# A change to a kernel

A Trainium2 kernel in raw Bass. Each change is traced through the code before it is run; then its result is given, and at the end why.

## The inputs

From the reference program:

~~~python
D_MODEL = 1024
BATCH = 1
SEQ = 128
DEPTH = 2
DEC_BATCH = 1
DEC_SEQ = 512
PAST_LEN = 128
GRID_W = 64
EPS = 1e-6
Q_BLOCK = 128
DA_H = 4
DA_HD = 64
DA_W = DA_H * 2 * DA_HD
ROPE_BASE = 10000.0
SSM_H = 8
SSM_P = 64
SSM_G = 2
SSM_HG = SSM_H // SSM_G
SSM_N = 128
SSM_DI = SSM_H * SSM_P
SSM_CHUNK = 128
CONV_W = 5
CONV_CH = SSM_DI + 2 * SSM_G * SSM_N
NA_H = 8
NA_HD = 64
NA_W = NA_H * NA_HD
WIN_R = 8
WIN_C = 16
QB_C = 16
IN_SIZES = (DA_W, DA_W, DA_W, SSM_DI, CONV_CH, 2 * SSM_H, NA_W, NA_W, NA_W)
IN_W = 3 * DA_W + SSM_DI + CONV_CH + 2 * SSM_H + 3 * NA_W
N_EXPERTS = 32
TOP_K = 4
EXPERT_FF = 128
SHARED_FF = 256
ROUTE_SCALE = 2.5
kernel_name = "hybrid_diffusion_trunk_step"
~~~

The reference program's inputs, by name, type and shape:

~~~text
x_prompt: float32 [1, 128, 1024]
x_sample: float32 [1, 512, 1024]
c: float32 [1, 1024]
cache_da_k: float32 [1, 2, 4, 128, 2, 64]
cache_da_v: float32 [1, 2, 4, 128, 128]
cache_na_k: float32 [1, 2, 8, 128, 64]
cache_na_v: float32 [1, 2, 8, 128, 64]
state_ssm_f: float32 [1, 2, 8, 64, 128]
state_ssm_b: float32 [1, 2, 8, 64, 128]
c_ctx: float32 [1024]
w_ada: float32 [2, 1024, 6144]
b_ada: float32 [2, 6144]
g_pre1: float32 [2, 1024]
g_post1: float32 [2, 1024]
g_pre2: float32 [2, 1024]
g_post2: float32 [2, 1024]
w_in: float32 [2, 1024, 4624]
w_gate: float32 [2, 1024, 3072]
da_lambda: float32 [2, 4, 64]
da_subln: float32 [2, 128]
ssm_conv_w: float32 [2, 5, 1024]
ssm_conv_b: float32 [2, 1024]
ssm_dt_bias: float32 [2, 2, 8]
ssm_a_log: float32 [2, 2, 8]
ssm_d: float32 [2, 8]
ssm_norm: float32 [2, 512]
na_rpb: float32 [2, 8, 15, 31]
w_br_da: float32 [2, 512, 1024]
w_br_ssm: float32 [2, 512, 1024]
w_br_na: float32 [2, 512, 1024]
w_out: float32 [2, 1024, 1024]
w_router: float32 [2, 1024, 32]
b_router: float32 [2, 32]
w_e_gate: float32 [2, 32, 1024, 128]
w_e_up: float32 [2, 32, 1024, 128]
w_e_down: float32 [2, 32, 128, 1024]
w_s_gate: float32 [2, 1024, 256]
w_s_up: float32 [2, 1024, 256]
w_s_down: float32 [2, 256, 1024]
~~~

## The kernel

This version passes the check below. Parts that the changes do not touch are left out, as marked.

~~~python
import math
from contextlib import ExitStack
import concourse.bass as bass
import numpy as np
from concourse import mybir
F32 = mybir.dt.float32
ALU = mybir.AluOpType
ACT = mybir.ActivationFunctionType
AX = mybir.AxisListType
P = 128
D = 1024
KT = D // P
DEPTH = 2
CTX = 128
LAT = 512
TOK = CTX + LAT
TILES = TOK // P
PAST = 128
GRID_W = 64
ROWS = LAT // GRID_W
EPS = 1e-6
DA_H, DA_HD = 4, 64
NA_H, NA_HD = 8, 64
# ... lines 24 to 26 left out
WIN_R, WIN_C, QB_C = 8, 16, 16
NBLK = GRID_W // QB_C
# ... lines 29 to 64 left out
def full_count(L, i):
    return 16 * sum(parts_of(L, j) for j in range(i % SLOTS, i + 1, SLOTS))
def tok(t):
    return slice(t * P, (t + 1) * P)
def col0(j):
    return min(max(QB_C * j - WIN_C // 2, 0), GRID_W - WCOLS)
def shape_constants():
# ... lines 72 to 90 left out
    mask = np.zeros((P, NBLK, NKEY), np.float32)
    for q in range(P):
        for j in range(NBLK):
# ... lines 94 to 106 left out
        self.sem, self.n = sem, 0
# ... lines 108 to 113 left out
def spread(ap, axis, n):
    ap = ap.unsqueeze(axis)
    shape = list(ap.shape)
    shape[axis] = n
    return ap.broadcast_to(shape)
def reverse(ap, *axes):
    dims = [list(d) for d in ap.ap]
# ... lines 121 to 125 left out
def load_section(cx, sp, L, i, first=False):
# ... lines 127 to 133 left out
    def fm(src, a, b, dst):
        sp.dma_start(dst, src[bass.ds(L, 1), :, a:b].rearrange("l (p k) n -> p (l k) n", k=KT)).then_inc(
# ... lines 136 to 143 left out
    elif kind == "br":
        src = w[{"a": "w_br_da", "s": "w_br_ssm", "n": "w_br_na"}[which]]
        sp.dma_start(slot.rearrange("p (k n) -> p k n", k=4),
                     src[bass.ds(L, 1)].rearrange("l (k p) n -> p (l k) n", p=P)).then_inc(lay.ring_full[s], 16)
# ... lines 148 to 160 left out
def project_fm(cx, pe, wide, c, lat, ctx, hT=None, kt_n=KT):
# ... lines 162 to 171 left out
class AdaJob:
    def __init__(self, cx, name, L, which, banks, fold_bank, slot, tmp, row):
        self.cx, self.L, self.which, self.banks, self.fold_bank = cx, L, which, banks, fold_bank
        self.slot, self.tmp, self.row = slot, tmp, row
# ... lines 176 to 181 left out
    def gates_to(self, i):
        return sum(self.is_gate(j) for j in range(i))
    def stores_to(self, i):
        return 32 * sum(not self.is_gate(j) for j in range(i % 2, i, 2))
# ... lines 186 to 210 left out
    def taken(self, pe, n):
# ... lines 212 to 214 left out
    def take(self, act, i):
        if not 0 <= i < len(self.which):
            return
        act.wait_ge(self.mm, i + 1)
        if self.stores_to(i):
            act.wait_ge(self.stored[i % 2], self.stores_to(i))
        if i >= 2 and self.gates_to(i - 1):
            act.wait_ge(self.fold_mm, self.gates_to(i - 1))
        act.activation(self.tmp[:, i % 2, :], self.cx.ps[:, self.banks[i % len(self.banks)], :], ACT.Copy).then_inc(
            self.out, 1)
        self.load(act, i + 1)
        if not self.is_gate(i):
            act.wait_ge(self.out, i + 1)
            section, half = self.which[i] // 2, self.which[i] % 2
            to = self.cx.mod_parts[self.L, MOD_OF[section]].rearrange("(j g) d -> g j d", g=2)
            for g in range(2):
                act.dma_start(to[g, :, half * SEC:(half + 1) * SEC], self.tmp[g:P:32, i % 2, :]).then_inc(
                    self.stored[i % 2], 16)
# ... lines 233 to 244 left out
    def settle(self, act):
        for b in range(2):
            n = 32 * sum(not self.is_gate(j) for j in range(b, len(self.which), 2))
# ... lines 248 to 251 left out
class NoJob:
# ... lines 253 to 258 left out
    def taken(self, pe, n):
# ... lines 260 to 262 left out
    def take(self, act, i):
        pass
# ... lines 265 to 283 left out
def finish_mods(cx, dve, sub, mods):
    step = cx.vlink
# ... lines 286 to 288 left out
    step(dve, dve.tensor_tensor(cx.mod_shift[:, sub, :, :].rearrange("p k g -> p g k"), mods.sums[:, 0, :, :],
                                spread(mods.bias[:, 0, :], 1, 2), ALU.add))
    step(dve, dve.tensor_tensor(mods.sums[:, 1, :, :], mods.sums[:, 1, :, :], spread(mods.bias[:, 1, :], 1, 2),
                                ALU.add))
    return dve.scalar_tensor_tensor(out=cx.mod_scale[:, sub, :, :].rearrange("p k g -> p g k"),
                                    in0=mods.sums[:, 1, :, :], scalar=1.0, in1=spread(mods.gain, 1, 2),
# ... lines 295 to 302 left out
def finish_gate(cx, dve, gate, bias, gain):
    step = cx.vlink
    step(dve, dve.tensor_tensor(gate[:, :, :], gate[:, :, :], spread(bias, 1, 2), ALU.add))
    step(dve, dve.tensor_tensor(gate[:, :, :], gate[:, :, :], spread(gain, 1, 2), ALU.mult))
# ... lines 307 to 310 left out
def stage_first(nc, cx):
    w = cx.w
    L = 0
    with ExitStack() as st:
        def sb(name, shape):
            return st.enter_context(nc.sbuf_tensor(name, shape, F32))
# ... lines 317 to 322 left out
        sem = cx.sem
        ps = cx.ps
# ... lines 325 to 340 left out
        def _(pe):
# ... lines 342 to 360 left out
            for k in range(KT):
# ... lines 362 to 364 left out
                for t in range(TILES):
                    out = ps[:, 4 + k % 4, 0:P] if t == 0 else ps[:, k % 4, tok(t - 1)]
                    ins = pe.transpose(out, xn[:, t, k:D:KT], cx.ident)
                ins.then_inc(sem("xnT_ready"), 1)
        @block.scalar
        def _(act):
# ... lines 371 to 375 left out
            for t in range(TILES):
                act.activation(xn[:, t, :], x[:, t, :], ACT.Square, accum_out=ms[:, 0, t:t + 1]).then_inc(
# ... lines 378 to 390 left out
        def _(dve):
# ... lines 392 to 394 left out
            step(dve, dve.reciprocal(ms[:, 2, :], ms[:, 1, :]))
# ... lines 396 to 401 left out
            dve.tensor_tensor(cx.mod_shift[:, 0, :, :], turned[:, 0, :, :], spread(mods.bias[:, 0, :], 2, 2), ALU.add)
            step(dve, dve.tensor_tensor(cx.mod_scale[:, 0, :, :], turned[:, 1, :, :], spread(mods.bias[:, 1, :], 2, 2),
                                        ALU.add))
            dve.scalar_tensor_tensor(out=cx.mod_scale[:, 0, :, :], in0=cx.mod_scale[:, 0, :, :], scalar=1.0,
                                     in1=spread(mods.gain, 2, 2), op0=ALU.add, op1=ALU.mult).then_inc(
# ... lines 407 to 412 left out
def conv_tile(t):
    a = 2 if t == 0 else 4 + t * P
    return slice(a, a + P)
def stage_ssm(nc, cx, L):
    w = cx.w
    sem = cx.sem
    LE, GT, GE, LT, ONES = cx.le, cx.gt, cx.ge, cx.lt, cx.ones
    with ExitStack() as st:
        def sb(name, shape):
            return st.enter_context(nc.sbuf_tensor(f"{name}_{L}", shape, F32))
# ... lines 423 to 448 left out
        ps = cx.ps
# ... lines 450 to 485 left out
        def _(pe):
            pe.wait_ge(sem("ssm_conv_in"), 48)
            pe.transpose(ps[:, 7, 0:52], rows[:, :], cx.ident[0:52, 0:52]).then_inc(sem("cols_turned"), 1)
            def xb(m):
# ... lines 490 to 493 left out
                c = slice((m % 4) * P, (m % 4 + 1) * P)
# ... lines 495 to 524 left out
            def turn_xb(t):
# ... lines 526 to 528 left out
                for m in range(4):
                    pe.transpose(ps[:, t % 2, m * P:(m + 1) * P], cv[m][:, conv_tile(t)], cx.ident)
                for m in range(2):
                    ins = pe.transpose(ps[:, 2 + t % 2, m * P:(m + 1) * P], cv[4 + m][:, conv_tile(t)], cx.ident)
                ins.then_inc(sem("xs_turned"), 1)
            def turn_h0(d):
                pe.wait_ge(sem("h0_loaded"), 32)
                for m in range(4):
                    ins = pe.transpose(ps[:, d, m * P:(m + 1) * P], am[:, 4 * d + m, :], cx.ident)
# ... lines 538 to 546 left out
            def turn_final(n):
                pe.wait_ge(sem("ds_used"), n + 1)
                for m in range(4):
                    ins = pe.transpose(ps[:, 2 + n, m * P:(m + 1) * P], tmp[:, m * P:(m + 1) * P], cx.ident)
# ... lines 551 to 601 left out
            ada.taken(pe, 8)
# ... lines 603 to 665 left out
            for m in range(4):
# ... lines 667 to 669 left out
                for t in range(TILES):
                    out = ps[:, 2 + m % 2, 0:P] if t == 0 else ps[:, m % 2, tok(t - 1)]
                    ins = pe.transpose(out, xs[:, t, m * P:(m + 1) * P], cx.ident)
                ins.then_inc(sem("ossm_turned"), 1)
        @block.scalar
        def _(act):
# ... lines 676 to 703 left out
            ada.take(act, 0)
# ... lines 705 to 707 left out
            ada.take(act, 1)
# ... lines 709 to 711 left out
            ada.take(act, 2)
# ... lines 713 to 719 left out
            ada.take(act, 3)
# ... lines 721 to 725 left out
            ada.take(act, 4)
# ... lines 727 to 731 left out
            ada.take(act, 5)
            conv_silu(7)
            z_out(1)
            ada.take(act, 6)
# ... lines 736 to 738 left out
            ada.take(act, 7)
# ... lines 740 to 766 left out
            def squares(t):
# ... lines 768 to 770 left out
                for g in range(SSM_G):
                    act.activation(xdd[:, t % 2, g * 256:(g + 1) * 256], xs[:, t, g * 256:(g + 1) * 256],
                                   ACT.Square, accum_out=st2[:, 0, 2 * t + g:2 * t + g + 1]).then_inc(
# ... lines 774 to 799 left out
        def _(pool):
# ... lines 801 to 809 left out
            for n, (d, t, _) in enumerate([(0, 0, 0), (1, 0, 0)] + steps):
                if n >= 2:
                    pool.wait_ge(sem("ds_mm"), n - 1)
                pool.tensor_tensor(by_head(xdd[:, n % 2, :]), by_head(xs[:, t, :]), spread(xco[:, d, t, :], 2, SSM_P),
                                   ALU.mult).then_inc(sem("xdd_ready"), 1)
            pool.wait_ge(sem("h0_turned"), 2)
            def triangle(n):
# ... lines 817 to 819 left out
                pool.tensor_tensor(am[:, :, :], spread(a[:, t, d * 8:(d + 1) * 8], 2, P), spread((LE, GE)[d], 1, 8),
                                   ALU.mult).then_inc(sem("am_ready"), 1)
            for t in range(TILES):
# ... lines 823 to 825 left out
                for d in range(2):
                    ins = pool.tensor_tensor(by_head(xdt[:, t % 2, d, :]), by_head(xs[:, t, :]),
                                             spread(dt[:, t, d * 8:(d + 1) * 8], 2, SSM_P), ALU.mult)
                ins.then_inc(sem("xdt_ready"), 1)
                y = xs[:, t, :]
                pool.tensor_tensor(by_head(y), by_head(y), spread(hb[:, 2, 0:8], 2, SSM_P), ALU.mult).then_inc(
# ... lines 832 to 834 left out
        def _(dve):
# ... lines 836 to 864 left out
            dve.tensor_tensor(dv[:, 0], ps[:, 6, 0:80].rearrange("p (t h) -> p t h", h=16),
                              spread(hb[:, 0, :], 1, TILES), ALU.add).then_inc(sem("dt_read"), 1)
# ... lines 867 to 875 left out
            step(dve, dve.reciprocal(dv[:, 6], dv[:, 5]))
# ... lines 877 to 885 left out
            dve.tensor_tensor(a, dv[:, 3], spread(hb[:, 1, :], 1, TILES), ALU.mult).then_inc(sem("a_ready"), 1)
# ... lines 887 to 895 left out
            for n, (d, t, slot) in enumerate([(0, 0, 0), (1, 0, 0)] + steps):
# ... lines 897 to 901 left out
                else:
# ... lines 903 to 908 left out
                    step(dve, dve.tensor_tensor(by_head(tmp[:, :]), by_head(old), spread(dec[:, 4 + d, t, :], 2, SSM_P),
# ... lines 910 to 912 left out
            for t in range(TILES):
                dve.wait_ge(sem("cb_mm"), t + 1)
                for d in range(2):
                    ins = dve.tensor_tensor(cbm[:, d, :, :], ps[:, 0, 0:256].rearrange("p (g l) -> p g l", g=2),
                                            spread((LE, GE)[d], 1, 2), ALU.mult)
# ... lines 918 to 921 left out
                for d in range(2):
# ... lines 923 to 925 left out
                    dve.tensor_tensor(m4, m4, spread(cbm[:, d, :, :], 2, 4), ALU.mult).then_inc(sem("mt_ready"), 1)
                y = xs[:, t, :]
                dve.wait_ge(sem("dx_ready"), t + 1)
                if t:
                    dve.wait_ge(sem("yoff_mm"), t)
                    for d in range(2):
                        step(dve, dve.tensor_tensor(by_head(tmp[:, :]), by_head(ps[:, 4 + d, :]),
                                                    spread(dec[:, d, t, :], 2, SSM_P), ALU.mult))
# ... lines 934 to 939 left out
            step(dve, dve.reciprocal(st2[:, 2, :], st2[:, 1, :]))
# ... lines 941 to 949 left out
def stage_mix_s(nc, cx, L):
    sem = cx.sem
    ps = cx.ps
    with ExitStack() as st:
# ... lines 954 to 958 left out
        def _(pe):
            wide = section_ready(cx, pe, ("br", "s")).rearrange("p (k n) -> p k n", k=4)
            for m in range(KT):
# ... lines 962 to 964 left out
                project_fm(cx, pe, wide, slice(m * P, (m + 1) * P), ps[:, b, :], ps[:, b + 1, 0:P], cx.oT, 4).then_inc(
# ... lines 966 to 980 left out
def stage_mix(nc, cx, L, n, branch, g0):
    sem = cx.sem
    ps = cx.ps
# ... lines 984 to 986 left out
    first, second = slice(0, HALF), slice(HALF, TOK)
    with ExitStack() as st:
        def sb(name, shape):
            return st.enter_context(nc.sbuf_tensor(f"{name}{n}_{L}", shape, F32))
# ... lines 991 to 993 left out
        S = sb("mix_S", [P, 2, 4, KH, P])
# ... lines 995 to 1003 left out
        def weights(eng, q):
            wide = section_ready(cx, eng, ("gate", g0 + q // 2)).rearrange("p (k n) -> p k n", k=KT)
            a = slice((q % 2) * 2 * P, (q % 2) * 2 * P + P)
            b = slice((q % 2) * 2 * P + P, (q % 2) * 2 * P + 2 * P)
# ... lines 1008 to 1134 left out
def stage_da(nc, cx, L):
    w = cx.w
    sem = cx.sem
    ps = cx.ps
    KW = TOK + PAST
    units = [(t, h) for t in range(TILES) for h in range(DA_H)]
    with ExitStack() as st:
        def sb(name, shape):
            return st.enter_context(nc.sbuf_tensor(f"{name}_{L}", shape, F32))
# ... lines 1144 to 1157 left out
        sm = sb("da_sm", [P, 2, 2])
        rc = sb("da_rc", [P, 2, 2])
# ... lines 1160 to 1193 left out
        def _(pe):
            for n in range(8):
# ... lines 1196 to 1200 left out
                c = slice(m * P, (m + 1) * P)
# ... lines 1202 to 1205 left out
                if n >= 2:
                    src = (qT if n - 2 < 4 else kT)[:, (n - 2) % 4, -LAT:]
                    if n >= 4:
                        pe.wait_ge(sem("da_sin"), n - 3)
                    pe.matmul(ps[:, 4 + n % 2, :], cx.rot, src, start=True, stop=True).then_inc(sem("da_rot"), 1)
# ... lines 1211 to 1213 left out
            ada.taken(pe, 8)
# ... lines 1215 to 1235 left out
            for h in range(DA_H):
                ins = pe.transpose(ps[:, 0, h * P:(h + 1) * P], stage[:, h, :], cx.ident)
            ins.then_inc(sem("da_kc_turned"), 1)
            for h in range(DA_H):
                ins = pe.transpose(ps[:, 1, h * P:(h + 1) * P], kT[:, h, 0:CTX], cx.ident)
# ... lines 1241 to 1245 left out
            def scores(u):
                t, h = units[u]
# ... lines 1248 to 1262 left out
            def turn(u):
                pe.wait_ge(sem("da_a_ready"), u + 1)
                keys = 1 if units[u][0] == 0 else 5
                for c in range(1, keys):
                    pe.transpose(ps[:, 6, (c - 1) * P:c * P], e[:, u % 2, 0, c * P:(c + 1) * P], cx.ident)
                if u:
                    pe.wait_ge(sem("da_o_out"), u)
                pe.transpose(ps[:, 7, 0:P], e[:, u % 2, 0, 0:P], cx.ident).then_inc(sem("da_turned"), 1)
            def values(u):
                t, h = units[u]
# ... lines 1273 to 1280 left out
            for u in range(len(units)):
                if u + 1 < len(units):
# ... lines 1283 to 1286 left out
            values(len(units) - 1)
            pe.wait_ge(sem("da_normed"), 1)
            for h in range(DA_H):
# ... lines 1290 to 1292 left out
                for t in range(TILES):
                    out = ps[:, 2 + h % 2, 0:P] if t == 0 else ps[:, h % 2, tok(t - 1)]
                    ins = pe.transpose(out, o[:, t, h * P:(h + 1) * P], cx.ident)
                ins.then_inc(sem("oda_turned"), 1)
        @block.scalar
        def _(act):
            ada.load(act, 0)
            for n in range(8):
                act.wait_ge(sem("da_mm"), n + 1)
                dst = qT if n < 4 else kT
                act.activation(dst[:, n % 4, -LAT:], ps[:, n % 2, :], ACT.Copy,
# ... lines 1304 to 1306 left out
                ada.take(act, n)
# ... lines 1308 to 1319 left out
            def evacuate(u):
# ... lines 1321 to 1323 left out
                if units[u][0]:
                    act.activation(aT[:, 1:5, :].rearrange("p c q -> p (c q)"), ps[:, 6, :], ACT.Copy)
                act.activation(aT[:, 0, :], ps[:, 7, 0:P], ACT.Copy).then_inc(sem("da_aT_out"), 1)
            def exps(u, m):
                t = units[u][0]
# ... lines 1329 to 1333 left out
                if t == 0:
                    src, dst = ps[:, b, 0:CTX], e[:, u % 2, m, 0:CTX]
                else:
                    src = ps[:, b:b + 2, 0:320]
                    dst = e[:, u % 2, m, :].rearrange("p (x k) -> p x k", x=2)
                act.activation(dst, src, ACT.Exp, bias=nmx[:, u % 2, m:m + 1],
                               accum_out=sm[:, u % 2, m:m + 1]).then_inc(sem("da_exp"), 1)
            def squares(t):
# ... lines 1342 to 1346 left out
                for h in range(DA_H):
                    act.activation(rt[:, 0, h * P:(h + 1) * P], o[:, t, h * P:(h + 1) * P], ACT.Square,
                                   accum_out=ss[:, 0, t * DA_H + h:t * DA_H + h + 1]).then_inc(sem("da_squares"), 1)
            exps(0, 0)
            exps(0, 1)
            for u in range(len(units)):
                if u + 1 < len(units):
                    exps(u + 1, 0)
                evacuate(u)
                if u + 1 < len(units):
# ... lines 1357 to 1367 left out
        def _(dve):
# ... lines 1369 to 1394 left out
            def maxima(u, m):
# ... lines 1396 to 1400 left out
                src = ps[:, b, 0:CTX] if units[u][0] == 0 else ps[:, b:b + 2, 0:320]
                dve.tensor_reduce(nmx[:, u % 2, m:m + 1], src, AX.X if units[u][0] == 0 else AX.XY, ALU.max,
                                  negate=True).then_inc(sem("da_max"), 1)
            def combine(u):
                keys = CTX if units[u][0] == 0 else PAST + LAT
                dve.wait_ge(sem("da_exp"), 2 * u + 2)
                step(dve, dve.reciprocal(rc[:, u % 2, :], sm[:, u % 2, :]))
                e0, e1 = e[:, u % 2, 0, 0:keys], e[:, u % 2, 1, 0:keys]
                step(dve, dve.tensor_scalar(co[:, u % 2:u % 2 + 1], sm[:, u % 2, 0:1], rc[:, u % 2, 1:2], ls[:, 5:6],
# ... lines 1410 to 1412 left out
            def take(u):
                t, h = units[u]
                dve.wait_ge(sem("da_o_mm"), u + 1)
                dve.tensor_scalar(o[:, t, h * P:(h + 1) * P], ps[:, 7, 256:384], rc[:, u % 2, 0:1], None,
                                  ALU.mult).then_inc(sem("da_o_out"), 1)
            maxima(0, 0)
            maxima(0, 1)
            for u in range(len(units)):
                if u + 1 < len(units):
                    maxima(u + 1, 0)
                combine(u)
                if u:
                    take(u - 1)
                if u + 1 < len(units):
                    maxima(u + 1, 1)
            take(len(units) - 1)
            dve.wait_ge(sem("da_rms"), 1)
            step(dve, dve.reciprocal(ss[:, 2, :], ss[:, 1, :]))
# ... lines 1431 to 1433 left out
                    ins = dve.scalar_tensor_tensor(out=x, in0=x, scalar=ss[:, 2, t * 4 + h:t * 4 + h + 1],
                                                   in1=sub[:, :], op0=ALU.mult, op1=ALU.mult)
            ins.then_inc(sem("da_normed"), 1)
            for h in range(DA_H):
                dve.wait_ge(sem("oda_turned"), h + 1)
                dve.tensor_copy(cx.oT[:, h, 0:CTX], ps[:, 2 + h % 2, 0:P]).then_inc(sem("oda_ctx"), 1)
def stage_na(nc, cx, L):
    w = cx.w
    sem = cx.sem
# ... lines 1443 to 1449 stand in the diff
        qT = sb("na_qT", [P, 4, TOK])
        kT = sb("na_kT", [P, 4, KW])
        v0 = sb("na_v0", [P, 2, 512])
        vlo = sb("na_vlo", [P, 4, 512])
        vg = sb("na_vg", [P, NBLK, 2, 512])
        raw = sb("na_raw", [P, 4, NKEY])
        mask = sb("na_mask", [P, NBLK, NKEY])
        bias = sb("na_bias", [P, 2, ALLK])
# ... lines 1458 to 1468 stand in the diff
        else:
            ada = NoJob()
        block = st.enter_context(nc.Block())
        def grid(ap):
            return ap.rearrange("p (r c) -> p r c", c=GRID_W)
# ... lines 1474 to 1480 stand in the diff
                sp.dma_start(raw[:, n % 4, :], src).then_inc(sem(f"na_raw{n % 4}"), 16)
            for n in range(4):
                load_raw(n)
            sp.dma_start(stage[:, :, :], w["cache_na_k"].rearrange("o l h n d -> (o l) h n d")[
                bass.ds(L, 1)].rearrange("o h n d -> n (o h) d")).then_inc(sem("na_cache_k"), 16)
            sp.dma_start(v0[:, 1, :].rearrange("p (h d) -> p h d", h=NA_H),
                         w["cache_na_v"].rearrange("o l h n d -> (o l) h n d")[bass.ds(L, 1)].rearrange(
                             "o h n d -> n (o h) d")).then_inc(sem("na_cache_v"), 16)
            sp.dma_start(mask[:, :, :].rearrange("p a b -> p (a b)"), w["k_mask"]).then_inc(sem("na_mask"), 16)
            load_behind(cx, sp, L, ("in", "nv"), ("in", "nv"))
            for t in range(1, TILES):
                sp.wait_ge(sem("na_v_out"), t + 1)
                sp.dma_start(cx.v_scratch[tok(t - 1), :], vlo[:, t - 1, :]).then_inc(sem("na_v_dumped"), 16)
            sp.wait_ge(sem("na_v_dumped"), 64)
            for j in range(NBLK):
# ... lines 1496 to 1503 left out
            sp.dma_start(cx.new_na_v.rearrange("o l h n d -> (o l) h n d")[bass.ds(L, 1)].rearrange(
                "o h n d -> n (o h) d"), v0[:, 0, :].rearrange("p (h d) -> p h d", h=NA_H)).then_inc(
                sem("na_stored"), 16)
            for n in range(4, NBLK * NA_H):
# ... lines 1508 to 1511 left out
        def _(pe):
# ... lines 1513 to 1519 left out
            for n in range(8):
# ... lines 1521 to 1525 left out
                c = slice(m * P, (m + 1) * P)
# ... lines 1527 to 1537 left out
            for c in range(4):
                ins = pe.transpose(ps[:, 0, c * P:(c + 1) * P],
                                   stage[:, 2 * c:2 * c + 2, :].rearrange("p h d -> p (h d)"), cx.ident)
            ins.then_inc(sem("na_kc_turned"), 1)
            for c in range(4):
                ins = pe.transpose(ps[:, 1, c * P:(c + 1) * P], kT[:, c, 0:CTX], cx.ident)
            ins.then_inc(sem("na_kc_turned"), 1)
            pe.wait_ge(sem("na_kc_out"), 1)
            pe.wait_ge(sem("na_k_staged"), 1)
            pe.wait_ge(sem("na_v_out"), TILES)
            pe.wait_ge(sem("na_cache_v"), 16)
            def scores(g):
                b, h = units[2 * g]
                if g >= 2:
# ... lines 1552 to 1558 stand in the diff
                out = [ps[:, 2 * (g % 2) + x, :] for x in range(2)]
                if b == 0:
                    for x in range(2):
                        pe.matmul(out[x][:, 0:CTX], q[x], k[x][:, 0:CTX], start=True, stop=True).then_inc(
                            sem("na_scores"), 1)
                else:
                    j = b - 1
                    for x in range(2):
                        pe.matmul(out[x][:, 0:NKEY], q[x],
                                  grid(k[x][:, CTX + PAST:KW])[:, :, col0(j):col0(j) + WCOLS], start=True, stop=True)
                    for x in range(2):
                        pe.matmul(out[x][:, NKEY:ALLK], q[x], k[x][:, CTX:CTX + PAST], start=True,
                                  stop=True).then_inc(sem("na_scores"), 1)
            def turn(u):
                pe.wait_ge(sem("na_exp"), u + 1)
                if u >= 2:
                    pe.wait_ge(sem("na_pT_out"), u - 1)
                for c in range(1 if units[u][0] == 0 else 3):
                    ins = pe.transpose(ps[:, 4 + u % 2, c * P:(c + 1) * P], pr[:, u % 2, c * P:(c + 1) * P], cx.ident)
                ins.then_inc(sem("na_turned"), 1)
# ... lines 1579 to 1589 stand in the diff
                        pe.wait_ge(sem("na_gathered"), 16 * 2 * NBLK)
                    for x in range(2):
# ... lines 1592 to 1603 stand in the diff
            scores(0)
            for u in range(len(units)):
                if u % 2 == 0 and u + 2 < len(units):
                    scores(u // 2 + 1)
# ... lines 1608 to 1615 stand in the diff
        def _(act):
            ada.load(act, 0)
            for t in range(TILES):
                act.wait_ge(sem("na_v_mm"), t + 1)
                dst = v0[:, 0, :] if t == 0 else vlo[:, t - 1, :]
                act.activation(dst, ps[:, 6 + t % 2, :], ACT.Copy).then_inc(sem("na_v_out"), 1)
            for n in range(8):
                act.wait_ge(sem("na_mm"), n + 1)
                if n < 4:
                    act.activation(reverse(qT[:, n, CTX:TOK].rearrange("p (j r c) -> p r j c", j=NBLK, r=ROWS), 1, 3),
                                   ps[:, n % 2, :].rearrange("p (r j c) -> p r j c", j=NBLK, r=ROWS), ACT.Copy,
                                   scale=NA_HD ** -0.5).then_inc(sem("na_lat_out"), 1)
                else:
                    act.activation(kT[:, n - 4, -LAT:], ps[:, n % 2, :], ACT.Copy).then_inc(sem("na_lat_out"), 1)
                if n % 2 == 0:
                    ada.take(act, n // 2)
# ... lines 1632 to 1637 left out
            def evacuate(u):
                act.wait_ge(sem("na_turned"), u + 1)
                if u >= 2:
                    act.wait_ge(sem("na_o_mm"), u - 1)
                c = 1 if units[u][0] == 0 else 3
                act.activation(pT[:, u % 2, 0:c, :].rearrange("p c q -> p (c q)"), ps[:, 4 + u % 2, 0:c * P],
                               ACT.Copy).then_inc(sem("na_pT_out"), 1)
            for u, (b, h) in enumerate(units):
                act.wait_ge(sem("na_max"), u + 1)
                if u >= 2:
# ... lines 1648 to 1657 stand in the diff
                    evacuate(u - 1)
            evacuate(len(units) - 1)
        @block.vector
        def _(dve):
            step = cx.vlink
            for x in range(2):
                ins = dve.memset(bias[:, x, NKEY:ALLK], 0.0)
            step(dve, ins)
            for n in range(8):
                dve.wait_ge(sem("na_mm"), n + 1)
                dve.tensor_scalar((qT if n < 4 else kT)[:, n % 4, 0:CTX], ps[:, 2 + n % 2, 0:P],
                                  NA_HD ** -0.5 if n < 4 else 1.0, None, ALU.mult).then_inc(sem("na_ctx_out"), 1)
            dve.wait_ge(sem("na_kc_turned"), 2)
            dve.tensor_copy(stage[:, :, :].rearrange("p h d -> p (h d)"), ps[:, 1, :]).then_inc(
                sem("na_k_staged"), 1)
            dve.wait_ge(sem("na_mask"), 16)
            def maxima(u):
                b, h = units[u]
                dve.wait_ge(sem("na_scores"), u + 1)
                if u >= 4:
                    dve.wait_ge(sem("na_exp"), u - 3)
                if b == 0:
# ... lines 1680 to 1686 stand in the diff
                dve.wait_ge(sem("na_bias_ready"), n + 1)
                if u >= 2:
                    dve.wait_ge(sem("na_turned"), u - 1)
                dve.tensor_tensor_reduce(out=pr[:, u % 2, :], in0=ps[:, u % 4, 0:ALLK], in1=bias[:, u % 2, :],
                                         scale=1.0, scalar=-3.0e38, op0=ALU.add, op1=ALU.max,
                                         accum_out=mx[:, u % 4:u % 4 + 1]).then_inc(sem("na_s_read"), 1)
# ... lines 1693 to 1709 stand in the diff
                        dst, s = cx.oT[:, c, 0:CTX], src[:, c, :]
                    else:
                        dst = grid(cx.oT[:, c, CTX:TOK])[:, :, QB_C * (b - 1):QB_C * b]
                        s = reverse(src[:, c, :].rearrange("p (r q) -> p r q", r=ROWS), 1, 2)
                    ins = dve.tensor_copy(dst, s)
# ... lines 1715 to 1729 stand in the diff
def stage_tail(nc, cx, L, m, x):
    w = cx.w
    sem = cx.sem
    ps = cx.ps
    with ExitStack() as st:
        def sb(name, shape, dt=F32):
            return st.enter_context(nc.sbuf_tensor(f"{name}_{L}", shape, dt))
        xn = m.rest
# ... lines 1738 to 1781 left out
        row = iota[:, 0:P]
# ... lines 1783 to 1871 left out
        def _(pe):
# ... lines 1873 to 1881 left out
            def turn_norm(t):
# ... lines 1883 to 1886 left out
                for k in range(KT):
                    ins = pe.transpose(ps[:, 4 + k // 4, (k % 4) * P:(k % 4 + 1) * P], xn[:, t, k:D:KT], cx.ident)
# ... lines 1889 to 1898 left out
            def rows_low(t):
# ... lines 1900 to 1902 left out
                for k in range(4):
                    ins = pe.transpose(ps[:, 6, k * P:(k + 1) * P], cx.hT[:, k, tok(t)], cx.ident)
                ins.then_inc(sem("rows_low_turned"), 1)
            def rows_high(t):
                pe.wait_ge(sem("h_high"), t + 1)
                pe.wait_ge(sem("rows_low_out"), t + 1)
                for k in range(4):
                    ins = pe.transpose(ps[:, 6, k * P:(k + 1) * P], cx.hT[:, 4 + k, tok(t)], cx.ident)
# ... lines 1911 to 1931 left out
            def shared(c, up):
                a = up * SFF + c * P
                b = 4 * c
                return project_fm(cx, pe, sh, slice(a, a + P), ps[:, b + up, :], ps[:, b + 2, up * P:(up + 1) * P])
# ... lines 1936 to 1950 left out
            for j in range(2):
                ins = pe.transpose(ps[0:1, 7, j * P:(j + 1) * P], ids[:, j:j + 1], cx.ident)
# ... lines 1953 to 1964 left out
            def turn(n, i=0):
# ... lines 1966 to 1970 left out
                for k in range(KT):
                    ins = pe.transpose(ps[:, k // 4, (k % 4) * P:(k % 4 + 1) * P], xg[:, b, k * P:(k + 1) * P],
                                       cx.ident)
                ins.then_inc(sem("x_turned"), 1)
            def up(n, i, s):
# ... lines 1976 to 1978 left out
                for k in range(KT):
                    for c in range(LANES):
                        rows = slice(c * GRAIN, (c + 1) * GRAIN)
# ... lines 1982 to 1985 left out
            def turn_hidden(n, i):
                b = n % 2
                pe.wait_ge(sem("tile_hid"), at(n + 1, i))
                pe.transpose(ps[:, 2 + b, 2 * P:3 * P], hid[:, b, :], cx.ident).then_inc(sem("hid_turned"), 1)
            def down(n, i, s):
# ... lines 1991 to 1994 left out
                for h in range(2):
                    for c in range(LANES):
                        rows = slice(c * GRAIN, (c + 1) * GRAIN)
# ... lines 1998 to 2019 left out
        def _(act):
# ... lines 2021 to 2032 left out
            for t in range(TILES):
# ... lines 2034 to 2037 left out
                act.activation(xn[:, t, :].rearrange("p (b n) -> p b n", b=2), ps[:, b:b + 2, :], ACT.Square,
                               accum_out=ms[:, 0, t:t + 1]).then_inc(sem("mixed_sq"), 1)
# ... lines 2040 to 2047 left out
                act.activation(xn[:, t, :], x[:, t, :], ACT.Square, accum_out=ms[:, 3, t:t + 1]).then_inc(
# ... lines 2049 to 2096 left out
        def _(dve):
# ... lines 2098 to 2115 left out
            for t in range(TILES):
                b = 2 * (t % 2)
                dve.wait_ge(sem("mixed_rms"), t + 1)
                step(dve, dve.reciprocal(ms[:, 2, t:t + 1], ms[:, 1, t:t + 1]))
# ... lines 2120 to 2128 left out
                step(dve, dve.reciprocal(ms[:, 5, t:t + 1], ms[:, 4, t:t + 1]))
# ... lines 2130 to 2142 left out
            step(dve, dve.tensor_tensor(sbias[:, :, :], s[:, :, :], spread(br[:, :], 1, TILES), ALU.add))
# ... lines 2144 to 2146 left out
            least = spread(top[:, :, TOP_K - 1], 2, NE)
# ... lines 2148 to 2154 left out
            step(dve, dve.tensor_tensor(order[:, :, :], order[:, :, :], spread(small[:, 1, :], 2, NE), ALU.is_le))
# ... lines 2156 to 2160 left out
            step(dve, dve.reciprocal(small[:, 3, :], small[:, 2, :]))
            dve.scalar_tensor_tensor(out=vals[:, 1, :, :], in0=gt[:, :, :], scalar=ROUTE_SCALE,
                                     in1=spread(small[:, 3, :], 2, NE), op0=ALU.mult, op1=ALU.mult)
# ... lines 2164 to 2178 left out
            step(dve, dve.tensor_tensor(wide, spread(key, 1, NE), spread(key, 2, NE), ALU.is_gt))
# ... lines 2180 to 2195 left out
            step(dve, dve.tensor_tensor(wide, spread(seq, 1, NE), spread(seq, 2, NE), ALU.is_lt))
            step(dve, dve.tensor_tensor(wide, wide, spread(lead, 1, NE), ALU.mult))
# ... lines 2198 to 2200 left out
            dve.tensor_tensor(vals[:, 0, :, :], pos[:, :, :], spread(begin, 1, TILES), ALU.add)
            step(dve, dve.tensor_copy(vals[:, 2, :, :], spread(tmp, 1, TILES)))
            for k in range(TOP_K):
                step(dve, dve.scalar_tensor_tensor(out=eq[:, :, :], in0=order[:, :, :], scalar=float(k + 1),
                                                   in1=mask[:, :, :], op0=ALU.is_equal, op1=ALU.mult))
                step(dve, dve.tensor_tensor(pick[:, :, :, :].rearrange("p v t e -> p v (t e)"),
                                            vals[:, :, :, :].rearrange("p v t e -> p v (t e)"),
                                            spread(eq[:, :, :].rearrange("p t e -> p (t e)"), 1, 3), ALU.mult))
# ... lines 2209 to 2215 left out
            dve.tensor_tensor(place, spread(row, 1, N_CHOICE), spread(inside, 2, P), ALU.is_equal)
            step(dve, dve.tensor_tensor(where[:, :, :], spread(iota[:, 0:TABLE], 1, N_CHOICE), spread(quad, 2, TABLE),
                                        ALU.is_equal))
            dve.tensor_tensor(where[:, :, :], where[:, :, :], spread(place_of, 2, TABLE), ALU.mult).then_inc(
# ... lines 2220 to 2264 left out
def stage_combine(nc, cx, L, m, x):
    sem = cx.sem
    ps = cx.ps
    BUFS = 8
    more = L + 1 < DEPTH
    with ExitStack() as st:
        def sb(name, shape):
            return st.enter_context(nc.sbuf_tensor(f"{name}_{L}", shape, F32))
# ... lines 2273 to 2283 left out
        def _(pe):
            def turn_norm(t):
# ... lines 2286 to 2288 left out
                for k in range(KT):
                    ins = pe.transpose(ps[:, 6 + k // 4, (k % 4) * P:(k % 4 + 1) * P], xn[:, t, k:D:KT], cx.ident)
# ... lines 2291 to 2310 left out
        def _(act):
            def norm(t):
                act.wait_ge(sem("x2_ready"), t + 1)
                act.activation(junk[:, t, :], x[:, t, :], ACT.Square, accum_out=fs[:, 3, t:t + 1]).then_inc(
# ... lines 2315 to 2327 left out
            for t in range(TILES):
                act.wait_ge(sem("co_done"), t + 1)
                act.activation(junk[:, t, :], acc[:, t, :], ACT.Square, accum_out=fs[:, 0, t:t + 1]).then_inc(
# ... lines 2331 to 2339 left out
        def _(sp):
# ... lines 2341 to 2351 left out
            for t in range(TILES):
# ... lines 2353 to 2355 left out
                dst = cx.y_prompt[0] if t == 0 else cx.y_sample[0, tok(t - 1), :]
                sp.dma_start(dst, x[:, t, :]).then_inc(sem("x_stored"), 16)
            sp.wait_ge(sem("x_stored"), 16 * TILES)
        @block.vector
        def _(dve):
# ... lines 2361 to 2367 left out
            for t in range(TILES):
                ins = dve.tensor_scalar(diag[:, t, :], cx.ident, m.gates[:, 0, t:t + 1], None, ALU.mult)
            ins.then_inc(sem("co_diag"), 1)
            def finish(t):
                dve.wait_ge(sem("co_rms"), t + 1)
                step(dve, dve.reciprocal(fs[:, 2, t:t + 1], fs[:, 1, t:t + 1]))
# ... lines 2374 to 2376 left out
            def norm(t):
                dve.wait_ge(sem("n1_rms"), t + 1)
                dve.reciprocal(fs[:, 5, t:t + 1], fs[:, 4, t:t + 1]).then_inc(sem("n1_rstd"), 1)
# ... lines 2380 to 2408 left out
def trunk(nc, w, outs):
    cx = Cx()
    cx.layer = 0
    cx.w = w
    (cx.y_prompt, cx.y_sample, cx.new_da_k, cx.new_da_v, cx.new_na_k, cx.new_na_v, cx.new_ssm_f,
     cx.new_ssm_b) = outs
    cx.v_scratch = nc.dram_tensor("v_scratch", [LAT, 512], F32, kind="Internal").ap()
    cx.h_rows = nc.dram_tensor("h_rows", [TOK, D], F32, kind="Internal").ap()
    cx.y_rows = nc.dram_tensor("y_rows", [TOP_K * TOK + 4, D], F32, kind="Internal").ap()
    cx.gate_rows = nc.dram_tensor("gate_rows", [DEPTH, 2, 2, D], F32, kind="Internal").ap()
    cx.mod_parts = nc.dram_tensor("mod_parts", [DEPTH, 4, 8, D], F32, kind="Internal").ap()
    cx.rpb_scratch = nc.dram_tensor("rpb_scratch", [DEPTH * NA_H, RPB_ROW], F32, kind="Internal").ap()
    with ExitStack() as st:
        def sb(name, shape):
            return st.enter_context(nc.sbuf_tensor(name, shape, F32))
        base = sb("base", [P, 7 * P])
        cx.fold = sb("fold", [P, 32])
        cx.eps = sb("eps", [P, 1])
        cx.eps4 = sb("eps4", [P, 1])
        cx.ring = sb("ring", [P, SLOTS, 4096])
        cx.hT = sb("hT", [P, KT, TOK])
        cx.mod_scale = sb("mod_scale", [P, 2, KT, 2])
        cx.mod_shift = sb("mod_shift", [P, 2, KT, 2])
        cx.csT = sb("csT", [P, KT, 32])
        cx.ps = st.enter_context(nc.psum_tensor("ps", [P, 8, 512], F32))
        cx.ident, cx.rot, cx.le, cx.gt, cx.ge, cx.lt, cx.ones = (base[:, n * P:(n + 1) * P] for n in range(7))
        half_sems = {}
        def sem(name):
            if name not in half_sems:
                half_sems[name] = cx.half.enter_context(nc.semaphore(f"{name}_{cx.layer}"))
            return half_sems[name]
        cx.lay = []
# ... lines 2441 to 2452 left out
        cx.sem = sem
# ... lines 2454 to 2456 left out
        with ExitStack() as once:
            pad = once.enter_context(nc.sbuf_tensor("rpb_pad", [DEPTH * NA_H, RPB_ROW], F32))
# ... lines 2459 to 2534 left out
~~~

## The check

Each version is built for the chip and then run in the instruction-level simulator with its race detector on. The run must end, and the outputs must be finite and agree with the reference within bounds. A version can fail by a data race, a semaphore race, a deadlock, NaN or inf, wrong values, a read of memory that it has not written, or a refusal by the build. The simulator fills memory that was never written with NaN and refuses most reads of bytes that still belong to an earlier tile.

## Change 1, to the kernel above

~~~diff
--- before.py
+++ after.py
@@ -1443,7 +1443,14 @@
     ps = cx.ps
     KW = TOK + PAST
     ALLK = NKEY + PAST
-    units = [(b, h) for b in range(1 + NBLK) for h in range(NA_H)]
+    units = []
+    for b in range(1, 1 + NBLK):
+        units += [(b, h) for h in range(4)] + [(0, 2 * b - 2), (0, 2 * b - 1)] + [(b, h) for h in range(4, NA_H)]
+    UPB = NA_H + 2
+    latent = [unit for unit in units if unit[0]]
+    taken = list(range(1, NBLK)) + [0, NBLK]
+    def latents_to(u):
+        return sum(b > 0 for b, h in units[:u])
     with ExitStack() as st:
         def sb(name, shape):
             return st.enter_context(nc.sbuf_tensor(f"{name}_{L}", shape, F32))
@@ -1458,11 +1465,12 @@
         pr = sb("na_pr", [P, 2, ALLK])
         pT = sb("na_pT", [P, 2, 3, P])
         o = vlo[:, 2:4, :]
+        oc = vlo[:, 1, :]
         stage = sb("na_stage", [P, NA_H, NA_HD])
         mx = sb("na_mx", [P, 4])
         nmx = sb("na_nmx", [P, 4])
-        sm = sb("na_sm", [P, 2, NA_H])
-        rc = sb("na_rc", [P, 2, NA_H])
+        sm = sb("na_sm", [P, 3, NA_H])
+        rc = sb("na_rc", [P, 3, NA_H])
         if L + 1 < DEPTH:
             ada = AdaJob(cx, "ada_n", L + 1, (8, 9, 10, 11), (4,), 5, sb("na_ada_w", [P, KT * SEC]),
                          cx.late[:, 0:2, 0:SEC], cx.late[0:2, 2, 0:SEC])
@@ -1474,7 +1482,7 @@
         @block.sync
         def _(sp):
             def load_raw(n):
-                b, h = units[NA_H + n]
+                b, h = latent[n]
                 at = h * RPB_ROW + RPB_FRONT + col0(b - 1) - QB_C * (b - 1)
                 src = bass.AP(tensor=cx.rpb_scratch.tensor, offset=L * (NA_H * RPB_ROW) + at,
                               ap=[[WCOLS, ROWS], [1, QB_C], [1, NKEY]])
@@ -1552,7 +1560,7 @@
                     if units[2 * g - 4][0] == 0:
                         pe.wait_ge(sem("na_exp"), 2 * g - 2)
                     else:
-                        pe.wait_ge(sem("na_s_read"), 2 * g - 2 - NA_H)
+                        pe.wait_ge(sem("na_s_read"), latents_to(2 * g - 2))
                 c = h // 2
                 q = [qT[64 * x:64 * x + 64, c, tok(b)] for x in range(2)]
                 k = [kT[64 * x:64 * x + 64, c, :] for x in range(2)]
@@ -1579,11 +1587,14 @@
             def values(u):
                 b, h = units[u]
                 pe.wait_ge(sem("na_pT_out"), u + 1)
-                if h == 0 and b >= 1:
-                    pe.wait_ge(sem("na_o_out"), b)
+                if h == 0 and b >= 2:
+                    pe.wait_ge(sem("na_o_out"), b - 1)
                 out = ps[:, 6, h * 64:(h + 1) * 64]
                 c = slice(h * 64, (h + 1) * 64)
                 if b == 0:
+                    if h >= 2 and h % 2 == 0:
+                        pe.wait_ge(sem("ona_out"), h // 2)
+                    out = ps[:, 7, (h % 2) * 64:(h % 2 + 1) * 64]
                     ins = pe.matmul(out, pT[:, u % 2, 0, :], v0[:, 0, c], start=True, stop=True)
                 else:
                     if b == 1 and h == 0:
@@ -1592,12 +1603,16 @@
                         pe.matmul(out, pT[:, u % 2, x, :], vg[:, b - 1, x, c], start=(x == 0), stop=False)
                     ins = pe.matmul(out, pT[:, u % 2, 2, :], v0[:, 1, c], start=False, stop=True)
                 ins.then_inc(sem("na_o_mm"), 1)
-            def output(b):
-                pe.wait_ge(sem("na_o_out"), b + 1)
+            def output(n):
+                b = taken[n]
                 if b:
-                    pe.wait_ge(sem("ona_out"), b)
+                    pe.wait_ge(sem("na_o_out"), b)
+                pe.wait_ge(sem("na_c_out"), min(n + 1, NBLK))
+                if n:
+                    pe.wait_ge(sem("ona_out"), n)
+                src = o[:, (b - 1) % 2, :] if b else oc
                 for c in range(4):
-                    ins = pe.transpose(ps[:, 7, c * P:(c + 1) * P], o[:, b % 2, c * P:(c + 1) * P], cx.ident)
+                    ins = pe.transpose(ps[:, 7, c * P:(c + 1) * P], src[:, c * P:(c + 1) * P], cx.ident)
                 ins.then_inc(sem("ona_turned"), 1)
             ada.taken(pe, 4)
             ada.folded(pe, 2)
@@ -1608,8 +1623,9 @@
                 turn(u)
                 if u:
                     values(u - 1)
-                if u % NA_H == 2 and u > NA_H:
-                    output(u // NA_H - 1)
+                if u % UPB == 2 and u > UPB:
+                    output(u // UPB - 1)
+            output(NBLK - 1)
             values(len(units) - 1)
             output(NBLK)
         @block.scalar
@@ -1648,10 +1664,10 @@
                     act.wait_ge(sem("na_turned"), u - 1)
                 if b == 0:
                     act.activation(pr[:, u % 2, 0:CTX], ps[:, u % 4, 0:CTX], ACT.Exp, bias=nmx[:, u % 4:u % 4 + 1],
-                                   accum_out=sm[:, b % 2, h:h + 1]).then_inc(sem("na_exp"), 1)
+                                   accum_out=sm[:, 2, h:h + 1]).then_inc(sem("na_exp"), 1)
                 else:
-                    if h == 0 and b >= 2:
-                        act.wait_ge(sem("na_o_out"), b - 1)
+                    if h == 0 and b >= 3:
+                        act.wait_ge(sem("na_o_out"), b - 2)
                     act.activation(pr[:, u % 2, :], pr[:, u % 2, :], ACT.Exp, bias=nmx[:, u % 4:u % 4 + 1],
                                    accum_out=sm[:, b % 2, h:h + 1]).then_inc(sem("na_exp"), 1)
                 if u:
@@ -1680,7 +1696,7 @@
                     dve.tensor_reduce(nmx[:, u % 4:u % 4 + 1], ps[:, u % 4, 0:CTX], AX.X, ALU.max,
                                       negate=True).then_inc(sem("na_max"), 1)
                     return
-                n = u - NA_H
+                n = latents_to(u)
                 dve.wait_ge(sem(f"na_raw{n % 4}"), 16 * (n // 4 + 1))
                 dve.tensor_tensor(bias[:, u % 2, 0:NKEY], raw[:, n % 4, :], mask[:, b - 1, :], ALU.add).then_inc(
                     sem("na_bias_ready"), 1)
@@ -1693,17 +1709,29 @@
                 dve.wait_ge(sem("na_s_read"), n + 1)
                 dve.tensor_scalar(nmx[:, u % 4:u % 4 + 1], mx[:, u % 4:u % 4 + 1], -1.0, None, ALU.mult).then_inc(
                     sem("na_max"), 1)
-            def take(b):
+            def take(b, u):
+                dve.wait_ge(sem("na_o_mm"), u)
+                dve.wait_ge(sem("na_exp"), u)
                 step(dve, dve.reciprocal(rc[:, b % 2, :], sm[:, b % 2, :]))
-                if b >= 2:
-                    dve.wait_ge(sem("ona_turned"), b - 1)
+                if b >= 3:
+                    dve.wait_ge(sem("ona_turned"), b - 2)
                 else:
                     dve.wait_ge(sem("na_v_dumped"), 64)
-                dve.tensor_tensor(o[:, b % 2, :].rearrange("p (h d) -> p h d", h=NA_H),
+                dve.tensor_tensor(o[:, (b - 1) % 2, :].rearrange("p (h d) -> p h d", h=NA_H),
                                   ps[:, 6, :].rearrange("p (h d) -> p h d", h=NA_H),
                                   spread(rc[:, b % 2, :], 2, NA_HD), ALU.mult).then_inc(sem("na_o_out"), 1)
-            def spill(b):
-                dve.wait_ge(sem("ona_turned"), b + 1)
+            def take_ctx(n, u):
+                pair = slice(2 * n, 2 * n + 2)
+                dve.wait_ge(sem("na_o_mm"), u)
+                dve.wait_ge(sem("na_exp"), u)
+                step(dve, dve.reciprocal(rc[:, 2, pair], sm[:, 2, pair]))
+                dve.wait_ge(sem("na_v_dumped"), 64)
+                dve.tensor_tensor(oc[:, n * P:(n + 1) * P].rearrange("p (x d) -> p x d", x=2),
+                                  ps[:, 7, 0:P].rearrange("p (x d) -> p x d", x=2), spread(rc[:, 2, pair], 2, NA_HD),
+                                  ALU.mult).then_inc(sem("na_c_out"), 1)
+            def spill(n):
+                b = taken[n]
+                dve.wait_ge(sem("ona_turned"), n + 1)
                 src = ps[:, 7, :].rearrange("p (c q) -> p c q", c=4)
                 for c in range(4):
                     if b == 0:
@@ -1715,15 +1743,14 @@
                 ins.then_inc(sem("ona_out"), 1)
             for u, (b, h) in enumerate(units):
                 maxima(u)
-                if u >= NA_H and h == 1:
-                    dve.wait_ge(sem("na_o_mm"), b * NA_H)
-                    dve.wait_ge(sem("na_exp"), b * NA_H)
-                    take(b - 1)
-                if u >= NA_H and h == 5:
-                    spill(b - 1)
-            dve.wait_ge(sem("na_o_mm"), len(units))
-            dve.wait_ge(sem("na_exp"), len(units))
-            take(NBLK)
+                if u % UPB == 1 and u > UPB:
+                    take(u // UPB, UPB * (u // UPB))
+                if u % UPB == 5 and u > UPB:
+                    spill(u // UPB - 1)
+                if u % UPB == 8:
+                    take_ctx(u // UPB, u - 2)
+            spill(NBLK - 1)
+            take(NBLK, len(units))
             spill(NBLK)
 def group_at(s):
     return s // 2 if s % 2 == 0 else GROUPS - 1 - s // 2
~~~

### Trace

1. Hunks in order.
- H1: `units` becomes four blocks of ten (`UPB`): (b,0..3), (0,2b-2), (0,2b-1), (b,4..7). Adds `latent` (32 units), `taken` = [1,2,3,0,4] and `latents_to`.
- H2: `oc = vlo[:, 1, :]`; `sm` and `rc` grow from 2 to 3 rows.
- H3: `load_raw` indexes `latent[n]`.
- H4: the `na_s_read` threshold in `scores`.
- H5: the `na_o_out` wait in `values`; context values go to bank 7 with an `ona_out` wait.
- H6: `output(n)` by `taken`, with the new semaphore `na_c_out`.
- H7: PE loop triggers and tail.
- H8: context sums in `sm[:, 2]`; the ACT wait moves to b >= 3.
- H9: `n = latents_to(u)`.
- H10: `take`, the new `take_ctx`, and `spill(n)`.
- H11: DVE loop triggers and tail.

2. Latents now come first. Are q and k ready for `scores(0)`? Its operands include `kT[:, c, CTX+PAST:KW]`, written by ACT with `na_lat_out`. The waits inside 1527 to 1537 are left out. `scores(0)` does follow `pe.wait_ge(sem("na_kc_out"), 1)`, whose producer sits on ACT after the eight `na_lat_out` copies. The Trainium skill (TensorE page) describes ACT as strict FIFO. Also, the transposes into `ps[:, 0]` and `ps[:, 1]` overwrite the banks that ACT reads at n=6 and n=7, so a safe transpose already requires those copies to have finished. Cached keys are covered by the `na_kc_out` wait. The printed lines show no gap here.

3. Score banks. Pairs stay whole because each context insertion is two units, so units 2g and 2g+1 share b. The bank is u%4.
- `scores(2)` (units 4,5): units[0] is latent, wait `na_s_read` >= latents_to(2) = 2.
- `scores(4)` (units 8,9): units[4] is context, wait `na_exp` >= 6, which covers units 4 and 5.
- `scores(6)`: units[8] is latent, latents_to(10) = 8.
- `scores(19)` (units 38,39): units[34] is context, `na_exp` >= 36.
Every threshold names the last reader of the bank.

4. DVE counts. `n = latents_to(u)`: u=6 gives 4, u=10 gives 8, u=39 gives 31. `na_bias_ready` and `na_s_read` rise once per latent, so `n + 1` is exact. Raw slot n%4 and `load_raw(n)` use the same latent order. The wait in 1508 to 1511 is left out; its index is still the latent number. `bias` and `pr` use u%2, and n keeps the parity of u. The `mx` and `nmx` slots are u%4 under `na_exp` >= u-3, and `na_max` rises once for every unit.

5. Does `values(0)` stall? It waits `na_gathered` >= 128. SP gathers after `na_v_dumped` 64, which rests on `na_v_out`, finished before the unit loop. Lines 1496 to 1503 are left out; nothing printed ties them to unit progress.

6. Bank 6. `take(1, 10)` runs at DVE u=11 and needs `na_o_mm` 10, that is `values(9)`, issued in PE trip 10. The next write of bank 6 is `values(10)` (b=2, h=0) in PE trip 11, waiting `na_o_out` >= 1. Before it, `turn(11)` needs exp 12 and hence `maxima(11)`, which DVE issues before `take`. No cycle. Blocks 3 and 4 wait 2 and 3, matching the takes at u=21 and u=31. Block 1 has no wait: the bank's earlier reader was the V copy, closed by `na_v_out` >= TILES.

7. In the unit loop bank 7 has three kinds of user: context values, their take, and transposes with their spill.
- `values(4)` and `values(5)` write columns 0:64 and 64:128. `take_ctx(0, 6)` at u=8 waits `na_o_mm` 6, so both are done.
- `output(0)` in PE trip 12 waits `na_o_out` 1 and `na_c_out` 1, after `take_ctx` has read.
- `values(14)` (h=2), in PE trip 15, waits `ona_out` 1 from `spill(0)` at DVE u=15. That spill needs only `maxima(15)`, whose scores were issued in PE trip 12, and `ona_turned` 1.
- `values(24)` waits 2 (`spill(1)`, u=25); `values(34)` waits 3 (`spill(2)`, u=35).
- Odd h follows even h with no reader between.
PE and DVE never hold the bank together. Each context group is one `start=True` matmul, so bit clearing in the bank harms no open sum.

8. The tail. PE: `output(3)` (b=0) waits `na_c_out` 4 from `take_ctx(3, 36)` at u=38 and `ona_out` 3. Then `values(39)`, then `output(4)` waits `na_o_out` 4 and `ona_out` 4. DVE: `spill(3)` needs `ona_turned` 4, `take(4, 40)` needs `na_o_mm` 40, `spill(4)` needs 5. The order alternates without a ring: output(3), spill(3) with values(39), take(4), output(4), spill(4).

9. The o slots. Blocks 1 to 4 use (b-1)%2 = 0,1,0,1. `take(3)` overwrites slot 0 after `ona_turned` 1, which is `output(0)` having read block 1; `take(4)` waits 2. `oc` overlays V tile 1, whose dump is included in `na_v_dumped` 64, and `take_ctx` waits for 64. Its pair n fills columns 128n to 128n+127, heads 2n and 2n+1, so four pairs fill what `output(3)` reads. `o` (rows 2,3) and `oc` (row 1) are disjoint.

10. The sums. Latent rows are 1,0,1,0. ACT at u=20 (b=3) waits `na_o_out` 1 before reusing row 1, and at u=30 waits 2. `take(b)` waits `na_exp` 10b, so all eight columns are written. Context row 2 is read by pair after `na_exp` 10k+6, which includes units 10k+4 and 10k+5. Does any reciprocal meet an unwritten column? No: `take` uses only rows 0 and 1, and `take_ctx` only its own pair.

11. pr and pT. `turn(u)` waits exp u+1; the next writer of the slot, ACT for context or DVE for latent, waits `na_turned` u-1. Evacuation waits `na_o_mm` u-1, and that count rises in u order for both kinds. A context unit fills `0:CTX` and one chunk is turned, so old columns are never used.

12. Operands. `rc[:, 2, pair]` is [128,2], spread to [128,2,64]; `ps[:, 7, 0:P]` gives [128,2,64]. One PSUM input, SBUF output, fp32: legal for VectorE. The two tables grow by 32 bytes each per partition, and one semaphore name is added; neither total can be formed from the printed lines.

13. Destinations. `spill` uses `b = taken[n]`: `CTX` columns for n=3, grid columns QB_C*(b-1) otherwise. All five regions of `cx.oT` are written once.

14. Weighing. No fault was met. The riskiest new access is context values sharing bank 7 with the transposes; `pe.wait_ge(sem("ona_out"), h // 2)` and the `na_c_out` wait close it. What remains is the left-out SP and PE lines and the semaphore budget. The version should pass.

Verdict before the run: it passes the check (chance of passing: 90 in 100).

### Result

The version passed the check. It also gave the right result on a Trainium2 chip.

## Why change 1 passed

A near version failed with a data race:

~~~text
PsumBankConflict: PSUM bank conflict (core 0): DVE READ(ps) and the earlier PE WRITE(ps) both use PSUM bank 0, partitions 0-31, and nothing orders them: the earlier instruction is PE instruction #1697 and engine DVE is only synchronized with PE instructions through #1696.
Prior Instruction I-4210 :  PE Matmult wait:S[na_pT_out_0]>=6 out=[dt.float32@ps_set+448:[[4096, 128], [1, 64]]] in=[dt.float32@na_v0_0_set+64:[[1024, 128], [1, 64]], dt.float32@na_pT_0_set+384:[[768, 128], [1, 128]]] start_tensor_calc=True stop_tensor_calc=True tile_size=(128, 128) tile_position=(0, 0)  update:S[na_o_mm_0]++1
[cut]
~~~

From that version to this one (the hunks that bear on the fault; 2 others are left out):

~~~diff
--- before.py
+++ after.py
@@ -1592,5 +1593,7 @@
                 c = slice(h * 64, (h + 1) * 64)
                 if b == 0:
-                    out = ps[:, h // 2, ALLK + (h % 2) * 64:ALLK + (h % 2 + 1) * 64]
+                    if h >= 2 and h % 2 == 0:
+                        pe.wait_ge(sem("ona_out"), h // 2)
+                    out = ps[:, 7, (h % 2) * 64:(h % 2 + 1) * 64]
                     ins = pe.matmul(out, pT[:, u % 2, 0, :], v0[:, 0, c], start=True, stop=True)
                 else:
@@ -1602,9 +1605,13 @@
                 ins.then_inc(sem("na_o_mm"), 1)
             def output(n):
-                pe.wait_ge(sem("na_o_out"), n + 1)
+                b = taken[n]
+                if b:
+                    pe.wait_ge(sem("na_o_out"), b)
+                pe.wait_ge(sem("na_c_out"), min(n + 1, NBLK))
                 if n:
                     pe.wait_ge(sem("ona_out"), n)
+                src = o[:, (b - 1) % 2, :] if b else oc
                 for c in range(4):
-                    ins = pe.transpose(ps[:, 7, c * P:(c + 1) * P], o[:, n % 2, c * P:(c + 1) * P], cx.ident)
+                    ins = pe.transpose(ps[:, 7, c * P:(c + 1) * P], src[:, c * P:(c + 1) * P], cx.ident)
                 ins.then_inc(sem("ona_turned"), 1)
             ada.taken(pe, 4)
@@ -1704,23 +1710,24 @@
                 dve.tensor_scalar(nmx[:, u % 4:u % 4 + 1], mx[:, u % 4:u % 4 + 1], -1.0, None, ALU.mult).then_inc(
                     sem("na_max"), 1)
-            def take(n, u):
-                b = taken[n]
+            def take(b, u):
                 dve.wait_ge(sem("na_o_mm"), u)
                 dve.wait_ge(sem("na_exp"), u)
-                if n >= 2:
-                    dve.wait_ge(sem("na_o_out"), n - 1)
-                    dve.wait_ge(sem("ona_turned"), n - 1)
+                step(dve, dve.reciprocal(rc[:, b % 2, :], sm[:, b % 2, :]))
+                if b >= 3:
+                    dve.wait_ge(sem("ona_turned"), b - 2)
                 else:
                     dve.wait_ge(sem("na_v_dumped"), 64)
-                step(dve, dve.reciprocal(rc[:, n % 2, :], sm[:, b % 2 if b else 2, :]))
-                if b == 0:
-                    src = ps[:, 0:4, ALLK:ALLK + P].rearrange("p c (x d) -> p c x d", x=2)
-                    dst = o[:, n % 2, :].rearrange("p (c x d) -> p c x d", c=4, x=2)
-                    by = spread(rc[:, n % 2, :].rearrange("p (c x) -> p c x", x=2), 3, NA_HD)
-                else:
-                    src = ps[:, 6, :].rearrange("p (h d) -> p h d", h=NA_H)
-                    dst = o[:, n % 2, :].rearrange("p (h d) -> p h d", h=NA_H)
-                    by = spread(rc[:, n % 2, :], 2, NA_HD)
-                dve.tensor_tensor(dst, src, by, ALU.mult).then_inc(sem("na_o_out"), 1)
+                dve.tensor_tensor(o[:, (b - 1) % 2, :].rearrange("p (h d) -> p h d", h=NA_H),
+                                  ps[:, 6, :].rearrange("p (h d) -> p h d", h=NA_H),
+                                  spread(rc[:, b % 2, :], 2, NA_HD), ALU.mult).then_inc(sem("na_o_out"), 1)
+            def take_ctx(n, u):
+                pair = slice(2 * n, 2 * n + 2)
+                dve.wait_ge(sem("na_o_mm"), u)
+                dve.wait_ge(sem("na_exp"), u)
+                step(dve, dve.reciprocal(rc[:, 2, pair], sm[:, 2, pair]))
+                dve.wait_ge(sem("na_v_dumped"), 64)
+                dve.tensor_tensor(oc[:, n * P:(n + 1) * P].rearrange("p (x d) -> p x d", x=2),
+                                  ps[:, 7, 0:P].rearrange("p (x d) -> p x d", x=2), spread(rc[:, 2, pair], 2, NA_HD),
+                                  ALU.mult).then_inc(sem("na_c_out"), 1)
             def spill(n):
                 b = taken[n]
@@ -1738,9 +1745,9 @@
                 maxima(u)
                 if u % UPB == 1 and u > UPB:
-                    take(u // UPB - 1, UPB * (u // UPB))
+                    take(u // UPB, UPB * (u // UPB))
                 if u % UPB == 5 and u > UPB:
                     spill(u // UPB - 1)
-                if u == len(units) - 3:
-                    take(NBLK - 1, len(units) - 4)
+                if u % UPB == 8:
+                    take_ctx(u // UPB, u - 2)
             spill(NBLK - 1)
             take(NBLK, len(units))
~~~

The riskiest place is where the context value matmuls land. They now go to `ps[:, 7, (h % 2) * 64:(h % 2 + 1) * 64]`, a bank no score uses. The near version put them in `ps[:, h // 2, ALLK + ...]`, the spare columns of score banks 0 to 3.

Its message fits unit 5 (head 1): `na_pT_out_0` >= 6, output `ps` + 448 (so ALLK is 384), `v0` + 64 and `pT` slot 1. PE issues `scores(4)`, `turn(6)` and then `values(5)` in trip 6. `maxima(8)` waits for 9 scores and `na_turned` >= 7, which is `turn(6)`, likely #1696. DVE then likely reads `ps[:, 0, 0:ALLK]` while #1697 writes columns 448 to 511 of the same bank. Disjoint columns do not help: the message and the Trainium skill's PSUM page both count by bank and 32-partition quadrant.

In bank 7 each handover has a wait. `take_ctx` waits `na_o_mm` 6, 16, 26 and 36. `output(n)` waits `na_c_out` `min(n + 1, NBLK)` before transposing over the pair. `values(14)`, `values(24)` and `values(34)` wait `ona_out` 1, 2 and 3, raised by the spills at u = 15, 25 and 35. First use at `values(4)` follows `na_v_out` >= TILES.

The trace in hindsight. The forecast was right. Step 7 decided it: it named bank 7 as shared by context values, `take_ctx`, transposes and spill, and gave the wait at each handover. Step 3 adds that each score bank's last reader is awaited, which suffices because no value matmul writes there any more. Step 2 partly rested on a left-out producer of `na_kc_out`, and step 5 on left-out gather lines. Steps 4 and 12 left the later raw loads, the space total and the semaphore budget open. The pass settles these doubts for the simulator and the build; the separate chip run gave the right result too.

To carry over. When matmul outputs move into spare columns or into another bank, list every engine that reads that bank and find a wait for each handover, counting by bank and quadrant, since separate columns do not keep two engines apart.
